# A change to a kernel

A Trainium2 kernel in Tile. Each change is traced through the code before it is run; then its result is given, and at the end why.

## The inputs

From the reference program:

~~~python
D_MODEL = 1024
BATCH = 1
SEQ = 512
DEPTH = 2
N_HEADS_ATTN = 8
HEAD_DIM = 64
ATTN_WIDTH = N_HEADS_ATTN * HEAD_DIM
ROPE_DIM = HEAD_DIM // 4
ROPE_THETA = 500000.0
IDX_HEADS = 8
IDX_DIM = 64
IDX_ROPE_DIM = IDX_DIM // 4
INDEX_TOPK = 256
Q_BLOCK = 64
LRU_WIDTH = 512
LRU_BLOCKS = 8
LRU_BLOCK_DIM = LRU_WIDTH // LRU_BLOCKS
CONV_WIDTH = 4
LRU_C = 8.0
GMLP_WIDTH = 512
GMLP_GROUPS = 8
GMLP_GROUP_DIM = GMLP_WIDTH // GMLP_GROUPS
CHUNK = 128
N_BRANCH = 3
BRANCH_WIDTH = 512
FFN_DIM = 4 * D_MODEL
PLE_DIM = 256
EPS = 1e-6
IN_SPLITS = (ATTN_WIDTH, ATTN_WIDTH, ATTN_WIDTH, IDX_HEADS * IDX_DIM, IDX_DIM, IDX_HEADS,
             LRU_WIDTH, LRU_WIDTH, GMLP_WIDTH, GMLP_WIDTH, N_BRANCH * D_MODEL)
IN_WIDTH = sum(IN_SPLITS)
kernel_name = 'hybrid_dsa_rglru_gmlp_block'
_drawn_inputs = setup_inputs
def setup_inputs(seed: int = 0) -> dict:
    key = jax.random.key(seed)
    ks = jax.random.split(key, 32)
    f32 = jnp.float32
    def nrm(k, shape, fan_in):
        return jax.random.normal(k, shape, f32) * (fan_in ** -0.5)
    def gain(k, n):
        return 1.0 + 0.05 * jax.random.normal(k, (DEPTH, n), f32)
    u = jax.random.uniform(ks[10], (DEPTH, LRU_WIDTH), f32, 0.9, 0.999)
    base = u ** (1.0 / LRU_C)
    lru_lambda = jnp.log(base) - jnp.log1p(-base)
    return {
        'x': jax.random.normal(ks[0], (BATCH, SEQ, D_MODEL), f32),
        'p': jax.random.normal(ks[1], (DEPTH, BATCH, SEQ, PLE_DIM), f32),
        'positions': jnp.broadcast_to(jnp.arange(SEQ, dtype=jnp.int32), (BATCH, SEQ)),
        'g_pre_mix': gain(ks[2], D_MODEL),
        'w_in': nrm(ks[3], (DEPTH, D_MODEL, IN_WIDTH), D_MODEL),
        'conv_w': nrm(ks[4], (DEPTH, CONV_WIDTH, LRU_WIDTH), CONV_WIDTH),
        'conv_b': 0.01 * jax.random.normal(ks[5], (DEPTH, LRU_WIDTH), f32),
        'w_rg_a': nrm(ks[6], (DEPTH, LRU_BLOCKS, LRU_BLOCK_DIM, LRU_BLOCK_DIM), LRU_BLOCK_DIM),
        'b_rg_a': 0.01 * jax.random.normal(ks[7], (DEPTH, LRU_WIDTH), f32),
        'w_rg_x': nrm(ks[8], (DEPTH, LRU_BLOCKS, LRU_BLOCK_DIM, LRU_BLOCK_DIM), LRU_BLOCK_DIM),
        'b_rg_x': 0.01 * jax.random.normal(ks[9], (DEPTH, LRU_WIDTH), f32),
        'lru_lambda': lru_lambda,
        'g_gmlp_v': gain(ks[11], GMLP_WIDTH),
        'w_spatial': nrm(ks[12], (DEPTH, GMLP_GROUPS, CHUNK, CHUNK), CHUNK),
        'b_spatial': 1.0 + 0.1 * jax.random.normal(ks[13], (DEPTH, GMLP_GROUPS, CHUNK), f32),
        'w_branch': nrm(ks[14], (DEPTH, N_BRANCH, BRANCH_WIDTH, D_MODEL), BRANCH_WIDTH),
        'w_out': nrm(ks[15], (DEPTH, D_MODEL, D_MODEL), D_MODEL),
        'g_post_mix': gain(ks[16], D_MODEL),
        'g_pre_ffn': gain(ks[17], D_MODEL),
        'w_ffn_up': nrm(ks[18], (DEPTH, D_MODEL, FFN_DIM), D_MODEL),
        'w_ffn_down': nrm(ks[19], (DEPTH, FFN_DIM, D_MODEL), FFN_DIM),
        'g_post_ffn': gain(ks[20], D_MODEL),
        'w_ple': nrm(ks[21], (DEPTH, PLE_DIM, D_MODEL), PLE_DIM),
        'w_ple_gate': nrm(ks[22], (DEPTH, D_MODEL, D_MODEL), D_MODEL),
        'g_post_ple': gain(ks[23], D_MODEL),
    }
def setup_inputs(seed=0):
    import zlib
    import numpy as np
    out = dict(_drawn_inputs(seed))
    spreads = {}
    factors = {'b_rg_a': 64.0, 'b_rg_x': 47.956, 'g_gmlp_v': 2.892, 'conv_b': 2.887}
    for name, (base, spread) in spreads.items():
        noise = np.random.default_rng([zlib.crc32(name.encode()), seed]).standard_normal(out[name].shape)
        drawn = base * np.exp(spread * noise) if base else spread * noise
        out[name] = __import__('jax').numpy.asarray(drawn.astype(out[name].dtype))
    for name, factor in factors.items():
        out[name] = (out[name] * factor).astype(out[name].dtype)
    return out
~~~

## The kernel

This version passes the check below. Parts that the changes do not touch are left out, as marked.

~~~python
from contextlib import contextmanager
import concourse.bass as bass
import concourse.tile as tile
from concourse import mybir
from concourse._compat import with_exitstack
from concourse.masks import make_identity
F32 = mybir.dt.float32
F32R = mybir.dt.float32r
BF16 = mybir.dt.bfloat16
I32 = mybir.dt.int32
AF = mybir.ActivationFunctionType
ALU = mybir.AluOpType
PSUM = bass.MemoryType.PSUM
DEPTH = 2
S = 512
D = 1024
KT = 8
TOPK = 128
EPS = 1e-6
NEG = -1.0e30
IDX_SCALE = (64 ** -0.5) * (8 ** -0.5)
ATT_SCALE = 64 ** -0.5
TILES = (
    ["ki"]
    + [f"qi{j}" for j in range(4)]
    + [f"q{j}" for j in range(4)]
    + [f"k{j}" for j in range(4)]
    + [f"xr{j}" for j in range(4)]
    + [f"gr{j}" for j in range(4)]
    + [f"zu{j}" for j in range(4)]
    + [f"g{n}_{d}" for n in range(3) for d in range(8)]
)
TILE_AT = {n: i for i, n in enumerate(TILES)}
V_PRE, V_POST, V_FFN, V_PFFN, V_PPLE = 0, 8, 16, 24, 32
V_CW, V_CB, V_BA, V_BX, V_LAM, V_GV = 40, 56, 60, 64, 68, 72
NVEC = 76
def f32v(ap):
    return ap.bitcast(F32)
@with_exitstack
def hybrid_block_kernel(ctx, tc, xT, pT, pos, vec, bsp, freq, w_in, w_tok, w_lru, w_sp, w_br, w_out, w_up, w_dn, w_ple, w_gate, out, depth=DEPTH, dbg=None):
    nc = tc.nc
    V, A, G, PE = nc.vector, nc.scalar, nc.gpsimd, nc.tensor
    cp = ctx.enter_context(tc.tile_pool(name="cp", bufs=1))
    wp = ctx.enter_context(tc.tile_pool(name="wp", bufs=1))
    tp = ctx.enter_context(tc.tile_pool(name="tp", bufs=1))
    ep = ctx.enter_context(tc.tile_pool(name="ep", bufs=1))
    pp = ctx.enter_context(tc.tile_pool(name="pp", bufs=1, space=PSUM))
    uid = [0]
    def nm(p):
        uid[0] += 1
        return f"{p}_{uid[0]}"
    def tmp(dt=F32):
        return tp.tile([128, S], dt, tag="tmp", name=nm("tmp"), bufs=NTMP)
    def small(n, tag="sm", bufs=8):
        return cp.tile([128, n], F32, tag=tag, name=nm(tag), bufs=bufs)
    def bank():
        return pp.tile([128, 512], F32, tag="ps", name=nm("ps"), bufs=8)
    def slot(tag, dt=F32, big=False):
        return cp.tile([128, 4, S] if big else [128, S], dt, tag=tag, name=nm(tag))
    NTMP = 11
    FULL = slice(0, S)
    HALVES = (slice(0, S // 2), slice(S // 2, S))
    def width(r):
        return r.stop - r.start
    NWB = 4
    LAG = 1
    TAIL = 3
    LEAD = 256
    ATT = 13
    WARM = 120
    FIRST = [0, 1, 4]
    for n, tag, bufs in ((4, "sm", 8), (4, "rt", 4), (32, "wi", 2), (8, "m8", 4), (1, "cnt", 4), (4, "sp8", 2), (4, "nsp8", 2), (2, "mx", 8), (8, "gp", 2)):
        small(n, tag, bufs)
    vecs = [(ep if l else cp).tile([128, NVEC], F32, tag=f"vec{l}", name=f"vec{l}") for l in range(depth)]
    ident = ep.tile([128, 128], F32, tag="ident", name="ident")
# ... lines 76 to 79 left out
    ones2 = ep.tile([128, 2], F32, tag="ones2", name="ones2")
    V.memset(ones2, 1.0)
    mhalf = ep.tile([128, 4], F32, tag="mhalf", name="mhalf")
    V.memset(mhalf, -0.5)
    BIAS = [ep.tile([128, 128 * (t + 1)], BF16, tag=f"bias{t}", name=f"bias{t}") for t in range(4)]
    V.memset(BIAS[3], 1.0)
    wps = bank()
    for _ in range(WARM):
        PE.matmul(wps[:, 0:64], BIAS[3][:, 0:128], BIAS[3][:, 0:64], start=True, stop=True)
    tri = BIAS[0]
    G.memset(tri, 0.0)
    G.affine_select(out=tri, in_=tri, compare_op=ALU.is_ge, fill=NEG, base=0, pattern=[[-1, 128]], channel_multiplier=1)
    fq = ep.tile([128, 8], F32, tag="fq", name="fq")
    posi = ep.tile([128, 4], I32, tag="posi", name="posi")
    cp.tile([128, LEAD // 4], F32, tag="lead", name="lead")
    X = [cp.tile([128, S], F32, tag=f"X{k}", name=f"X{k}") for k in range(KT)]
    ropeC = cp.tile([128, S], F32, tag="ropeC", name="ropeC")
    ropeS = cp.tile([128, S], F32, tag="ropeS", name="ropeS")
    def rope_tables():
# ... lines 99 to 101 left out
        angs = [buf[:, 32 * i:32 * i + 32] for i in range(5)]
        ang = angs.pop()
        a3 = ang.rearrange("p (t f) -> p t f", t=4)
        V.tensor_tensor(a3, pf[:, :, None].to_broadcast([128, 4, 8]), fq[:, None, :].to_broadcast([128, 4, 8]), op=ALU.mult)
# ... lines 106 to 110 left out
        for dst, quarter in ((ropeC, 0.25), (ropeS, 0.0)):
            n = angs.pop()
            V.tensor_scalar(n, ang, 1.0 / two_pi, quarter, op0=ALU.mult, op1=ALU.add)
            V.tensor_scalar(n, n, magic, magic, op0=ALU.add, op1=ALU.subtract)
            r = angs.pop()
            V.scalar_tensor_tensor(r, n, -c1, ang, op0=ALU.mult, op1=ALU.add)
            V.scalar_tensor_tensor(r, n, -c2, r, op0=ALU.mult, op1=ALU.add)
# ... lines 118 to 121 left out
            r3 = r.rearrange("p (t f) -> p t f", t=4)
            tok = tmp()
            t4 = tok.rearrange("p (t h c) -> p t h c", t=4, h=2)
            V.memset(tok, 1.0 if quarter else 0.0)
            for h in range(2):
                V.tensor_scalar(t4[:, :, h, 0:8], r3, 1.0 if quarter else -1.0, None, op0=ALU.mult)
                V.tensor_copy(t4[:, :, h, 8:16], r3)
            ps = bank()
            for t in range(4):
                PE.transpose(ps[:, t * 128:(t + 1) * 128], tok[:, t * 128:(t + 1) * 128], ident)
            A.copy(dst, ps)
    order = []
    for l in range(depth):
        def t_in(n, l=l):
            order.append((("in", l, n), w_in[l, TILE_AT[n]]))
        def t_tok(n, l=l):
            for c in range(4):
                order.append((("tok", l, n, c), w_tok[l, n, c]))
        for j in range(4):
            t_in(f"xr{j}")
        t_in("ki")
        for j in range(4):
            t_in(f"qi{j}")
        t_tok(1)
        for j in range(4):
            t_in(f"zu{j}")
        order.append((("sp", l), w_sp[l]))
        for j in range(4):
            t_in(f"gr{j}")
        order.append((("lru", l), w_lru[l]))
        for d in range(8):
            t_in(f"g2_{d}")
# ... lines 154 to 166 left out
        for d in range(8):
            order.append((("out", l, d), w_out[l, d]))
        def up(hq):
            for i in range(8):
                order.append((("up", l, hq, i), w_up[l, hq * 8 + i]))
        def down(hq):
            for d in range(8):
                order.append((("dn", l, hq, d), w_dn[l, hq, d]))
        up(0)
        up(1)
        down(0)
        up(2)
        down(1)
        up(3)
        down(2)
        down(3)
        for c in range(2):
            order.append((("ple", l, c), w_ple[l, c]))
        for d in range(8):
            order.append((("gate", l, d), w_gate[l, d]))
    prepared = {}
    LA = NWB - 1
    nprep = [0]
    nget = [0]
    def prep():
        i = nprep[0]
        nprep[0] += 1
        key, src = order[i]
        raw = wp.tile([128, 1024], F32, tag="wr", name=nm("wr"), bufs=3)
        nc.sync.dma_start(raw, src)
        if key[0] == "sp":
            r3 = raw.rearrange("p (g t) -> p g t", g=8)
            G.affine_select(out=r3, in_=r3, compare_op=ALU.is_ge, fill=0.0, base=0, pattern=[[0, 8], [1, 128]], channel_multiplier=-1)
        hi = wp.tile([128, 1024], F32R, tag="wh", name=nm("wh"), bufs=NWB)
        lo = wp.tile([128, 1024], F32R, tag="wl", name=nm("wl"), bufs=NWB)
        A.copy(hi, raw)
        V.tensor_sub(lo, raw, f32v(hi))
        prepared[key] = (hi, lo)
    def getw(key, ahead=LA):
        assert order[nget[0]][0] == key, (order[nget[0]][0], key)
        nget[0] += 1
        while nprep[0] < min(nget[0] + ahead, len(order)):
            prep()
        return prepared.pop(key)
    clk = [0.0]
    later = []
    queues = []
    def defer(us, fn):
        later.append((clk[0] + us, uid[0], fn))
        uid[0] += 1
    def run_later(force=False):
        while later:
            later.sort(key=lambda e: e[:2])
            if not force and later[0][0] > clk[0]:
                return
            later.pop(0)[2]()
    def add_task(q, gen):
        q["wait"].append(gen)
    def run_tasks():
        for q in queues:
            while len(q["act"]) < q["max"] and q["wait"]:
                q["act"].append([clk[0], q["wait"].pop(0)])
            for a in list(q["act"]):
                if a[0] <= clk[0]:
                    try:
                        a[0] = clk[0] + next(a[1])
                    except StopIteration:
                        q["act"].remove(a)
    def tick(us):
        clk[0] += us
        run_later()
        run_tasks()
    def finish(q):
        run_later(force=True)
        while q["act"] or q["wait"]:
            tick(0.3)
    def mm3(ps, wh, wl, xh, xl, start, stop):
        PE.matmul(ps, wh, xh, start=start, stop=False)
        PE.matmul(ps, wl, xh, start=False, stop=False)
        PE.matmul(ps, wh, xl, start=False, stop=stop)
    def gemm(ps, w, xs, kk, c0=0, st=None, r=FULL):
        h3, l3 = [v.rearrange("p (k c) -> p k c", k=kk) for v in w]
        for k in range(kk):
            if st is not None and k == kk - 2:
                st.partial()
            mm3(ps, h3[:, k, c0:c0 + 128], l3[:, k, c0:c0 + 128], xs[k][0][:, r], xs[k][1][:, r], k == 0, k == kk - 1)
            tick(0.65 * width(r) / S)
    @contextmanager
    def ordered(last):
        cur = nc.cur_bb
        n0 = len(cur.bb.instructions)
        yield
        for i in cur.bb.instructions[n0:]:
            if i.engine in last:
                tc.add_manual_dep(i, last[i.engine], mybir.DependencyInfo(mybir.DependencyClass.NoSync, mybir.DependencyReason.DATA), reason="ordered")
            last[i.engine] = i.name
    def gemm_halves(keys, xs, evac, done):
        ws = [getw(key, LA if i == 0 else 0) for i, key in enumerate(keys)]
        for r in HALVES:
            for i, w in enumerate(ws):
                ps = bank()[:, :S // 2]
                gemm(ps, w, xs, KT, r=r)
                evac(i, r, ps)
                if r is HALVES[1] and nprep[0] < len(order):
                    prep()
            done(r)
    def gemm_arriving(keys, xs, source, ranges, arrived=None, lag=LAG, tail=TAIL):
        n = len(keys)
        ws = [getw(key, 0) for key in keys[:-1]]
        pss = [bank() for _ in keys]
        last = {}
        for r in ranges:
            gen = source(r)
            for k in range(KT):
                with ordered(last):
                    next(gen)
                    todo = [(o, k) for o in range(len(ws))]
                    if len(ws) < n and k == lag:
                        ws.append(getw(keys[-1], 0))
                        todo += [(n - 1, q) for q in range(k + 1)]
                    if r is ranges[-1] and k >= KT - tail:
                        todo = [] if k < KT - 1 else [(o, q) for o in range(n) for q in range(KT - tail, KT)]
                    for i, (o, q) in enumerate(todo):
                        h3, l3 = [v.rearrange("p (k c) -> p k c", k=KT) for v in ws[o]]
                        for m in range(3):
                            PE.matmul(pss[o][:, r], (h3, l3, h3)[m][:, q], xs[q][m // 2][:, r], start=q == 0 and m == 0, stop=q == KT - 1 and m == 2)
                        if r is ranges[-1] and q == KT - 1 and o < n - 1:
                            prep()
                tick(0.65 * len(todo) * width(r) / S)
            if arrived is not None:
                arrived(r)
        while nprep[0] < nget[0] + LA:
            prep()
        return pss
    def split(src, hi, lo, scale=None):
        if scale is None:
            A.copy(hi, src)
            V.tensor_sub(lo, src, f32v(hi))
        else:
            A.activation(hi, src, AF.Copy, scale=scale)
            V.scalar_tensor_tensor(lo, src, scale, f32v(hi), op0=ALU.mult, op1=ALU.subtract)
    sacc = cp.tile([128, S], F32, tag="sacc", name="sacc")
    class Stats:
        def __init__(self, late=()):
            self.late = late
            self.n = {}
            self.q = {}
            self.ps = {}
            self.rt = small(4, "rt", 4)
        def square(self, src, r=FULL):
            n = self.n.setdefault((r.start, r.stop), self.n.get((0, S), 0))
            q = sacc[:, r] if n == 0 else tmp()[:, :width(r)]
            A.activation(q, src, AF.Square)
            self.q[r.start, r.stop] = q
        def accumulate(self, r=FULL):
            n = self.n[r.start, r.stop]
            if 0 < n < (KT - 1 if r in self.late else KT):
                G.tensor_add(sacc[:, r], sacc[:, r], self.q[r.start, r.stop])
            self.n[r.start, r.stop] = n + 1
        def add(self, src, r=FULL):
            self.square(src, r)
            self.accumulate(r)
        def products(self, ps, a, r, start, stop):
            n = width(r) // 128
            for t in range(n):
                PE.matmul(ps[:, 2 * t:2 * t + 2], a[:, t * 128:(t + 1) * 128], ones2, start=start and t == 0, stop=stop and t == n - 1)
        def partial(self, r=FULL):
            self.ps[r.start, r.stop] = bank()
            self.products(self.ps[r.start, r.stop], sacc[:, r], r, True, False)
        def rstd_tok(self, div, r=FULL):
            key = r.start, r.stop
            if r not in self.late:
                ps = bank()
                self.products(ps, sacc[:, r], r, True, True)
            else:
                if key not in self.ps:
                    self.partial(r)
                ps = self.ps[key]
                self.products(ps, self.q[key], r, False, True)
            n = width(r) // 128
            ms = small(4)[:, :n]
            V.tensor_scalar(ms, ps[:, 0:2 * n:2], 1.0 / div, EPS, op0=ALU.mult, op1=ALU.add)
            G.tensor_tensor(self.rt[:, r.start // 128:r.stop // 128], ms, mhalf[:, :n], op=ALU.pow)
        def rstd_bc(self, r=FULL):
            ps = bank()[:, :width(r)]
            for t in range(width(r) // 128):
                c = r.start // 128 + t
                PE.transpose(ps[:, t * 128:(t + 1) * 128], self.rt[:, c:c + 1].to_broadcast([128, 128]), ident)
            return ps
        def row(self, div, dst):
            def complete(r):
                def tok():
                    self.rstd_tok(div, r)
                    defer(3.0, lambda: A.copy(dst[:, r], self.rstd_bc(r)))
                defer(2.2, tok)
            return complete
    class Norm:
        def __init__(self, st, div, tiles):
            self.gens = {}
            self.st, self.div, self.tiles = st, div, tiles
        def complete(self, r):
            def tok():
                self.st.rstd_tok(self.div, r)
                defer(3.0, bc)
            def bc():
                self.gens[r.start] = self.tiles(r, self.st.rstd_bc(r))
            defer(2.2, tok)
        def source(self, r):
            while r.start not in self.gens:
                tick(0.1)
            return self.gens[r.start]
    XS = [(slot(f"xh{k}", F32R), slot(f"xl{k}", F32R)) for k in range(KT)]
    def x_tiles(r, xs, g=None, st=None, ys=None, bc=None, gp=None, on_g=()):
        def updated(d):
            if ys is not None and d < KT:
                if gp is None:
                    V.tensor_mul(ys[d][:, r], ys[d][:, r], bc)
                else:
                    V.scalar_tensor_tensor(ys[d][:, r], ys[d][:, r], gp[:, d:d + 1], bc, op0=ALU.mult, op1=ALU.mult)
                (G if d in on_g else V).tensor_add(X[d][:, r], X[d][:, r], ys[d][:, r])
        updated(0)
        for d in range(KT):
            x = X[d][:, r]
            if xs is not None:
                hi, lo = [v[:, r] for v in xs[d]]
                if g is None:
                    A.copy(hi, x)
                else:
                    A.activation(hi, x, AF.Copy, scale=g[:, d:d + 1])
                if st is not None:
                    st.square(x, r)
            updated(d + 1)
            if st is not None:
                st.accumulate(r)
            if xs is not None:
                if g is None:
                    V.tensor_sub(lo, x, f32v(hi))
                else:
                    V.scalar_tensor_tensor(lo, x, g[:, d:d + 1], f32v(hi), op0=ALU.mult, op1=ALU.subtract)
            yield d
    nc.sync.dma_start(vecs[0], vec[0])
# ... lines 408 to 410 left out
    for key, src in order[:3]:
        raw = wp.tile([128, 1024], F32, tag="wr", name=nm("wr"), bufs=3)
        hi = wp.tile([128, 1024], F32R, tag="wh", name=nm("wh"), bufs=NWB)
        lo = wp.tile([128, 1024], F32R, tag="wl", name=nm("wl"), bufs=NWB)
        prepared[key] = (hi, lo)
        chunks.append((src, raw, hi, lo))
    nprep[0] = 3
    for k in range(KT):
        if k in FIRST:
            c = slice(128 * k, 128 * (FIRST + [KT])[FIRST.index(k) + 1])
            for src, raw, hi, lo in chunks:
                nc.sync.dma_start(raw[:, c], src[:, c])
        nc.sync.dma_start(X[k], xT[k])
    def first_parts(k):
        if k in FIRST:
            c = slice(128 * k, 128 * (FIRST + [KT])[FIRST.index(k) + 1])
            for src, raw, hi, lo in chunks:
                split(raw[:, c], hi[:, c], lo[:, c])
    for l in range(1, depth):
        nc.scalar.dma_start(vecs[l], vec[l])
    for l in range(depth):
        vc = vecs[l]
        def col(c):
            return vc[:, c:c + 1]
        if l == 0:
            st = Stats()
            def gen():
                tiles = x_tiles(FULL, XS, vc[:, V_PRE:V_PRE + 8], st)
                for k in range(KT):
                    first_parts(k)
                    yield next(tiles)
            gen0 = gen()
        else:
            st = st_next
        R = cp.tile([128, S], F32, tag="R", name=nm("R"))
        rt = st.rt
        first = gemm_arriving([("in", l, f"xr{j}") for j in range(3)], XS, norm.source if l else lambda r: gen0, HALVES if l else (FULL,), st.row(D, R), 0, TAIL if l else 1)
        def proj(name, ahead=LA):
            ps = bank()
            gemm(ps, getw(("in", l, name), ahead), XS, KT)
            return ps
        if l == 0:
            rope_tables()
        first.append(proj("xr3"))
        run_later(force=True)
        Cr, Sr = tmp(), tmp()
        V.tensor_mul(Cr, ropeC, R)
        G.tensor_mul(Sr, ropeS, R)
        SHUF = list(range(8, 16)) + list(range(0, 8)) + list(range(16, 32))
        def rope(ps, n=128):
            t1, u = tmp(), tmp()
            V.tensor_mul(t1[:n], ps[:n], Cr[:n])
            V.stream_shuffle(u[:n], ps[:n], mask=SHUF)
            G.tensor_mul(u[:n], u[:n], Sr[:n])
            G.tensor_add(t1[:n], t1[:n], u[:n])
            return t1
        def tokens(n, fn):
            ws = [[v.rearrange("p (k c) -> p k c", k=2) for v in getw(("tok", l, n, c), LA if c == 0 else 0)] for c in range(4)]
            for t0 in (0, 2):
                pss = [bank(), bank()]
                for k in range(KT):
                    wh, wl = [v[:, k % 2] for v in ws[k // 2]]
                    for t, ps in enumerate(pss, t0):
                        xh, xl = [v[:, t * 128:(t + 1) * 128] for v in XS[k]]
                        for i, (x, w) in enumerate(((xh, wh), (xl, wh), (xh, wl))):
                            PE.matmul(ps, x, w, start=k == 0 and i == 0, stop=k == KT - 1 and i == 2)
                        tick(0.65)
                    if t0 == 2 and k in (1, 3, 5):
                        prep()
                for t, ps in enumerate(pss, t0):
                    fn(t, ps)
        idxq = {"wait": [], "act": [], "max": 1}
        attq = {"wait": [], "act": [], "max": 1}
        queues[:] = [idxq, attq]
        XC = []
        for j in range(4):
# ... lines 487 to 497 left out
            XC.append((xc, xh, xl))
        ps = proj("ki")
        kf = rope(ps, 64)
        kih, kil = slot("M0", F32R), slot("M1", F32R)
# ... lines 502 to 506 left out
        WI = small(32, "wi", 2).rearrange("p (t h) -> p t h", t=4)
        def wi_turn():
            pw = bank()
            for t in range(1, 4):
                PE.transpose(pw[:, t * 128:(t + 1) * 128], wf[:, t * 128:(t + 1) * 128], ident)
            for t in range(1, 4):
                V.tensor_scalar(WI[:, t, :], pw[:, t * 128 + 64:t * 128 + 72], rt[:, t:t + 1], IDX_SCALE, op0=ALU.mult, op1=ALU.mult)
        defer(9, wi_turn)
        def stacked(f, q0, q1):
            for s, q in enumerate((q0, q1)):
                r, other = slice(64 * s, 64 * s + 64), slice(64 - 64 * s, 128 - 64 * s)
                A.copy(q[r], f[r])
                V.tensor_sub(q[other], f[r], f32v(q[r]))
            return q0, q1
        QI = []
        for j in range(4):
            ps = proj(f"qi{j}")
            QI.append(stacked(rope(ps), slot(f"A{j}", F32R), slot(f"A{4 + j}", F32R)))
        def qk(a, b, c, d, jobs):
            prs = [(bank(), bank()) for _ in jobs]
            for pr, (t, n) in zip(prs, jobs):
                for s in range(2):
                    PE.matmul(pr[s][:, :n], a[s][:, t * 128:(t + 1) * 128], b[s][:, :n], start=True, stop=False)
            for pr, (t, n) in zip(prs, jobs):
                for s in range(2):
                    r = slice(64 * s, 64 * s + 64)
                    PE.matmul(pr[s][:, :n], c[s][r, t * 128:(t + 1) * 128], d[s][r, :n], start=False, stop=True)
                clk[0] += 4 * 0.216 * n / 512
            return prs
        def qk_full(a, b, d, t, n):
            pr = (bank(), bank())
            for m, e in enumerate((b, d)):
                for s in range(2):
                    PE.matmul(pr[s][:, :n], a[s][:, t * 128:(t + 1) * 128], e[:, :n], start=m == 0, stop=m == 1)
            clk[0] += 4 * 0.23 * n / 512
            return pr
        def scores(t, sc):
            n = 128 * (t + 1)
            qs = slice(t * 128, (t + 1) * 128)
            for j in range(4):
                pr = qk_full(QI[j], kih, kil, t, n)
                for s in range(2):
                    rl = tmp()
                    A.activation(rl[:, :n], pr[s][:, :n], AF.Relu)
                    w = WI[:, t, 2 * j + s:2 * j + s + 1]
                    if j == 0 and s == 0:
                        V.tensor_scalar(sc[:, :n], rl[:, :n], w, None, op0=ALU.mult)
                    else:
# ... lines 555 to 557 left out
        def indexer():
            sc = {t: tmp() for t in (1, 2, 3)}
            for t in (1, 2, 3):
                yield from scores(t, sc[t])
            for t in (1, 2, 3):
                yield from select(t, sc[t])
# ... lines 564 to 586 left out
        run_later(force=True)
        defer(9, lambda: add_task(idxq, indexer()))
        bs = tmp()
        for h in range(2):
# ... lines 591 to 594 left out
        def zv_rms():
            ss = small(4)
            for t in range(4):
                q = tmp()
                A.activation(q, gz[:, t, :], AF.Square, accum_out=ss[:, t:t + 1])
            V.tensor_scalar(ss, ss, 1.0 / 512, EPS, op0=ALU.mult, op1=ALU.add)
            rv = small(4)
            G.tensor_tensor(rv, ss, mhalf, op=ALU.pow)
            for t in range(4):
                split(gz[:, t, :], zvh[:, t, :], zvl[:, t, :], scale=rv[:, t:t + 1])
        def zv_gelu(t, ps):
            A.activation(gz[:, t, :], ps, AF.Gelu_apprx_tanh, scale=rt[:, t:t + 1])
        tokens(1, zv_gelu)
        zv_rms()
        gzu = slot("V1", F32, True)
        for j in range(4):
            ps = proj(f"zu{j}")
            zz = tmp()
            V.tensor_mul(zz, ps, R)
            A.activation(gzu[:, j], zz, AF.Gelu_apprx_tanh)
        run_later(force=True)
        wsh, wsl = [w.rearrange("p (j c) -> p j c", j=4) for w in getw(("sp", l))]
        GG = []
        def gelu_gate(j, ahead=LA):
            ps = proj(f"gr{j}", ahead)
            zz = tmp()
            V.tensor_mul(zz, ps, R)
            gg = slot(f"M{j}")
            A.activation(gg, zz, AF.Gelu_apprx_tanh)
            GG.append(gg)
        MX = []
        for j in range(4):
            mx = tmp()
            m3 = mx.rearrange("p (c t) -> p c t", c=4)
            fs = slice(j * 128, (j + 1) * 128)
            for hf in range(2):
                ps = bank()
                p3 = ps.rearrange("p (c t) -> p c t", c=2)
                for c in range(2):
                    cc = 2 * hf + c
                    mm3(p3[:, c], zvh[:, cc, fs], zvl[:, cc, fs], wsh[:, j], wsl[:, j], True, True)
                for s in range(2):
                    r = slice(64 * s, 64 * s + 64)
# ... lines 638 to 643 left out
            if j % 2 == 1:
                gelu_gate(j // 2, LA if j == 3 else LA - 1)
        ych, ycl = slot("V0", F32R, True), slot("V1", F32R, True)
        YC = []
# ... lines 648 to 667 left out
            V.tensor_mul(h, h, z2)
            V.tensor_scalar(h, h, 1.0 / c, None, op0=ALU.add)
        V.tensor_mul(h, h, z)
        V.tensor_scalar(h, h, 2.0, None, op0=ALU.mult)
        V.tensor_scalar(y, y, 0.0, None, op0=ALU.max)
        V.tensor_add(h, h, y)
        sp8 = small(4, "sp8", 2)
        V.tensor_scalar(sp8, h, 8.0, None, op0=ALU.mult)
        nsp8 = small(4, "nsp8", 2)
        V.tensor_scalar(nsp8, h, -8.0, None, op0=ALU.mult)
        def gate(n, d, ahead=LA):
            ps = proj(f"g{n}_{d}", ahead)
            zz = tmp() if n else slot(f"B{d}")
            V.tensor_mul(zz, ps, R)
            A.activation(zz, zz, AF.Tanh, scale=0.5)
            return zz
        for j in range(2, 4):
            gelu_gate(j)
        w3 = [w.rearrange("p (k c) -> p k c", k=8) for w in getw(("lru", l))]
        Rg = []
        for j in range(4):
            if j == 2:
                th0 = gate(2, 0, ahead=LA - 1)
            xc, xh, xl = XC[j]
            pr, pi = bank(), bank()
            mm3(pr, w3[0][:, j], w3[1][:, j], xh, xl, True, True)
            mm3(pi, w3[0][:, 4 + j], w3[1][:, 4 + j], xh, xl, True, True)
            r, i = tmp(), tmp()
            A.activation(r, pr, AF.Sigmoid, bias=col(V_BA + j))
            A.activation(i, pi, AF.Sigmoid, bias=col(V_BX + j))
            G.tensor_mul(xc, xc, i)
            Rg.append(r)
            tick(1.3)
        YB = []
        AS = []
        def recurrence():
            for j in range(4):
# ... lines 705 to 727 left out
        MA = [None] * 8
        def branch(n, d, w, y, th):
            ps = bank()
            gemm(ps, w, y, 4, c0=(d % 2) * 128)
            if n == 2:
                MA[d] = slot(f"M{d}")
                V.scalar_tensor_tensor(MA[d], th, 1.0, ps, op0=ALU.add, op1=ALU.mult)
            else:
                V.scalar_tensor_tensor(th, th, 1.0, ps, op0=ALU.add, op1=ALU.mult)
                (G if n else V).tensor_add(MA[d], MA[d], th)
        def gated(n, ys, first=None, ds=range(8)):
            for d in ds:
                th = first if first is not None and d == 0 else gate(n, d)
                if d % 2 == 0:
                    w = getw(("br", l, n, d // 2), ahead=1)
                branch(n, d, w, ys, th)
        gated(2, YC, th0)
        finish(recq)
        KK = [slot("K0", F32R, True), slot("K1", F32R, True)]
        VV = [slot("V0", F32R, True), slot("V1", F32R, True)]
        Q, YA = [], [None] * 4
        def attention(j):
            q2, ql = Q[j]
            kk = KK[0][:, j], KK[1][:, j]
            vv = VV[j // 2]
            L = {}
            def logits(*ts):
                prs = qk(q2, kk, (ql, ql), kk, [(t, max(128 * (t + 1), 256)) for t in ts])
                for t, pr in zip(ts, prs):
                    softmax(t, pr)
            def softmax(t, pr):
                n = 128 * (t + 1)
                for s in range(2):
                    if t == 0:
                        L[-1, s] = tmp()
                    L[t, s] = L[-1, s][:, 256 * t:256 * t + n] if t < 2 else tmp()[:, :n]
                    lt = L[t, s]
                    mx = small(2, "mx", 8)
                    V.tensor_tensor_reduce(lt, pr[s][:, :n], BIAS[t], scale=-ATT_SCALE, scalar=3.0e38, op0=ALU.add, op1=ALU.min, accum_out=mx[:, 0:1])
                    A.activation(lt, lt, AF.Exp, scale=-1.0, bias=mx[:, 0:1], accum_out=mx[:, 1:2])
                    V.reciprocal(mx[:, 1:2], mx[:, 1:2])
                    A.activation(lt, lt, AF.Copy, scale=mx[:, 1:2])
            def turn(s, qp, kp):
                t0, t1, k0, k1 = 2 * qp, 2 * qp + 1, 2 * kp, 2 * kp + 1
                blocks = [(k0, t0), (k0, t1), (k1, t0), (k1, t1)]
                if k1 > t0:
                    blocks.pop(2)
                width = 128 * len(blocks)
                pt = bank()
                for c, (kt, t) in enumerate(blocks):
                    PE.transpose(pt[:, c * 128:(c + 1) * 128], L[t, s][:, kt * 128:(kt + 1) * 128], ident)
                clk[0] += 0.11 * len(blocks)
                ph, pl = tmp(F32R), tmp(F32R)
                split(pt[:, :width], ph[:, :width], pl[:, :width])
                return s, qp, kp, width, ph, pl
            def values(po, s, qp, kp, width, ph, pl):
                o = po[:, s * 256:(s + 1) * 256]
                k0, k1 = 2 * kp, 2 * kp + 1
                mm3p = ((k0, slice(0, 256), slice(0, 256)), (k1, slice(512 - width, 256), slice(256, width)))
                c0 = (j % 2) * 256 + s * 128
                for i, p in enumerate((ph, pl)):
                    for kt, oc, pc in mm3p:
                        PE.matmul(o[:, oc], vv[:, kt, c0:c0 + 128], p[:, pc], start=i == 0 and kt == 0, stop=i == 1 and kt == 2 * qp + 1)
                clk[0] += 0.43
            def store(po, qp):
                yh, yl = YA[j]
                qs = slice(qp * 256, (qp + 1) * 256)
                y = tmp()[:, :256]
                for s in range(2):
                    r, c = slice(64 * s, 64 * s + 64), slice(s * 256, (s + 1) * 256)
                    A.copy(y[r], po[0:64, c])
                    V.tensor_add(y[r], y[r], po[64:128, c])
                split(y, yh[:, qs], yl[:, qs])
# ... lines 801 to 831 left out
        def v_split(t, ps):
            for a in range(2):
                p3 = ps[:, a * 256:(a + 1) * 256].rearrange("p (g c) -> p g c", g=4)
                v4 = VV[a][:, t].rearrange("p (g b c) -> p g b c", g=4, b=2)
                split(p3, v4[:, :, 0], v4[:, :, 1], scale=rt[:, t:t + 1])
# ... lines 837 to 851 left out
        TH = [gate(0, d) for d in range(8)]
# ... lines 853 to 855 left out
        M = []
# ... lines 857 to 863 left out
        Y = [slot(f"M{d}") for d in range(8)]
        st = Stats()
        st2 = Stats()
        def out_evac(d, r, ps):
            st.add(ps, r)
            A.activation(Y[d][:, r], ps, AF.Copy, scale=col(V_POST + d))
# ... lines 870 to 875 left out
        R = cp.tile([128, S], F32, tag="R", name=nm("R"))
        first = gemm_arriving([("up", l, 0, i) for i in range(4)], XS, norm.source, HALVES, st2.row(D, R))
        ps = bank()
# ... lines 879 to 881 left out
        H = {}
        F = []
        def ffn_up(hq):
# ... lines 885 to 889 left out
            for i in range(8):
                if hq == 0 and i < 5:
                    ps = first[i]
                else:
                    ps = bank()
                    gemm(ps, getw(("up", l, hq, i)), XS, KT)
                t = tmp()
                V.tensor_mul(t, ps, R)
                V.scalar_tensor_tensor(t, t, 0.0, t, op0=ALU.max, op1=ALU.mult)
                split(t, H[hq][i][0], H[hq][i][1])
        def ffn_down(hq):
            for d in range(8):
                ps = bank()
                gemm(ps, getw(("dn", l, hq, d)), H[hq], KT, st=st3 if (hq, d) == (3, 7) else None)
                if hq == 0:
                    F.append(slot(f"M{d}"))
                    A.copy(F[d], ps)
                else:
                    V.tensor_add(F[d], F[d], ps)
                if hq == 3:
                    st3.add(F[d])
# ... lines 911 to 924 left out
        PL = [slot("K0", F32, True), slot("K1", F32, True)]
        for c in range(2):
            w = getw(("ple", l, c), ahead=1)
            if c == 1:
                bc = st3.rstd_bc()
            for i in range(4):
                ps = bank()
                gemm(ps, w, [(pv[:, k], pv[:, 2 + k]) for k in range(2)], 2, c0=i * 128)
                A.copy(PL[c][:, i], ps)
        gen3 = x_tiles(FULL, XS, ys=F, bc=bc, gp=vc[:, V_PFFN:V_PFFN + 8], on_g=(1, 2, 3, 5, 6))
        first = gemm_arriving([("gate", l, i) for i in range(4)], XS, lambda r: gen3, (FULL,))
        P = [slot(f"B{d}") for d in range(8)]
        st4 = Stats(late=HALVES if l == depth - 1 else ())
        def gate_evac(d, r, ps):
            pd = P[d][:, r]
            A.activation(pd, ps, AF.Tanh, scale=0.5)
            V.scalar_tensor_tensor(pd, pd, 1.0, PL[d // 4][:, d % 4, r], op0=ALU.add, op1=ALU.mult)
            st4.add(pd, r)
        for d in range(5):
            if d < 4:
                ps = first[d]
            else:
                ps = bank()
                gemm(ps, getw(("gate", l, d)), XS, KT)
            gate_evac(d, FULL, ps)
        gp = small(8, "gp", 2)
        V.tensor_scalar(gp, vc[:, V_PPLE:V_PPLE + 8], 0.5, None, op0=ALU.mult)
        if l < depth - 1:
            g_next = vecs[l + 1][:, V_PRE:V_PRE + 8]
            st_next = Stats()
            def tiles(r, bc, P=P, gp=gp, g_next=g_next, st_next=st_next):
                return x_tiles(r, XS, g_next, st_next, P, bc, gp, (1, 3, 5))
        else:
            def tiles(r, bc, P=P, gp=gp):
                return x_tiles(r, None, ys=P, bc=bc, gp=gp, on_g=(0, 3, 6))
        norm = Norm(st4, 4 * D, tiles)
        gemm_halves([("gate", l, d) for d in (5, 6, 7)], XS, lambda i, r, ps: gate_evac(5 + i, r, ps), norm.complete)
    for r in HALVES:
        for d in norm.source(r):
            (nc.sync if d % 2 == 0 else nc.scalar).dma_start(out[d, :, r], X[d][:, r])
_FREQ = [1.0, 0.1939227432012558, 0.03760603070259094, 0.007292664609849453, 0.0014142135623842478, 0.00027424818836152554, 5.3182957344688475e-05, 1.0313385246263351e-05]
def _freq():
    import numpy as np
    return np.tile(np.array(_FREQ, np.float32), (128, 1))
def _pack(inputs):
    import numpy as np
    def c(a):
        return np.ascontiguousarray(a)
    n = {k: np.asarray(v) for k, v in inputs.items()}
    L = DEPTH
    r = {}
    r["xT"] = c(n["x"][0].T).reshape(8, 128, S)
    r["pT"] = c(n["p"][:, 0].transpose(0, 2, 1).reshape(L, 2, 128, S).transpose(0, 2, 1, 3))
    r["pos"] = c(n["positions"].reshape(4, 128).T)
    def cols(a):
        return a.reshape(L, -1, 128).transpose(0, 2, 1)
    r["vec"] = c(np.concatenate(
        [cols(n[k]) for k in ("g_pre_mix", "g_post_mix", "g_pre_ffn", "g_post_ffn", "g_post_ple", "conv_w", "conv_b", "b_rg_a", "b_rg_x", "lru_lambda", "g_gmlp_v")],
        axis=2))
    r["bsp"] = c(n["b_spatial"].reshape(L, 4, 2, 128).transpose(0, 2, 1, 3).reshape(L, 2, 512))
    r["freq"] = _freq()
    def tiles(w, nk):
        m = w.shape[2] // 128
        return c(w.reshape(L, nk, 128, m, 128).transpose(0, 3, 2, 1, 4).reshape(L, m, 128, nk * 128))
    w = n["w_in"]
    q, k, v, qi, ki, wi, rest = np.split(w, np.cumsum([512, 512, 512, 512, 64, 8]).tolist(), axis=2)
    pad = np.zeros((L, D, 56), w.dtype)
    xr_zu, zv, g = np.split(rest, [1536, 2048], axis=2)
    r["w_in"] = tiles(np.concatenate([ki, wi, pad, qi, q, k, xr_zu, g], axis=2), 8)
    r["w_tok"] = c(np.stack([v, zv], 1).reshape(L, 2, 4, 2, 128, 512).transpose(0, 1, 2, 4, 3, 5).reshape(L, 2, 4, 128, 1024))
    lru = np.zeros((L, 128, 8, 128), w.dtype)
    for i, key in enumerate(("w_rg_a", "w_rg_x")):
        for b in range(8):
            o = 64 * (b % 2)
            lru[:, o:o + 64, 4 * i + b // 2, o:o + 64] = n[key][:, b]
    r["w_lru"] = lru.reshape(L, 128, 1024)
    r["w_sp"] = c(n["w_spatial"].transpose(0, 3, 1, 2).reshape(L, 128, 1024))
    r["w_br"] = c(n["w_branch"].reshape(L, 3, 4, 128, 4, 256).transpose(0, 1, 4, 3, 2, 5).reshape(L, 3, 4, 128, 1024))
    r["w_out"] = tiles(n["w_out"], 8)
    r["w_up"] = tiles(n["w_ffn_up"], 8)
    r["w_dn"] = c(n["w_ffn_down"].reshape(L, 4, 8, 128, 8, 128).transpose(0, 1, 4, 3, 2, 5).reshape(L, 4, 8, 128, 1024))
    r["w_ple"] = c(n["w_ple"].reshape(L, 2, 128, 2, 512).transpose(0, 3, 2, 1, 4).reshape(L, 2, 128, 1024))
    r["w_gate"] = tiles(n["w_ple_gate"], 8)
    return r
def kernel(**inputs):
    import numpy as _np
    import concourse.bacc as _bacc
    import concourse.tile as _tile
    from concourse.bass_utils import run_bass_kernel_spmd as _run
    nc = _bacc.Bacc("TRN2", target_bir_lowering=False, num_devices=1)
    arrays, args = {}, {}
    for name, a in _pack(inputs).items():
        arrays[f"in_{name}_dram"] = a
        args[name] = nc.dram_tensor(f"in_{name}_dram", a.shape, mybir.dt.from_np(a.dtype), kind="ExternalInput").ap()
    args["out"] = nc.dram_tensor("out_0_dram", (8, 128, S), F32, kind="ExternalOutput").ap()
    with _tile.TileContext(nc) as tc:
        hybrid_block_kernel(tc, **args)
    r = _run(nc, [arrays], core_ids=[0])
    got = r.results[0]["out_0_dram"]
    return _np.ascontiguousarray(_np.asarray(got).reshape(D, S).T).reshape(1, S, D)
~~~

## The check

Each version is built for the chip and then run in the instruction-level simulator with its race detector on. The run must end, and the outputs must be finite and agree with the reference within bounds. A version can fail by a data race, a semaphore race, a deadlock, NaN or inf, wrong values, a read of memory that it has not written, or a refusal by the build. The simulator fills memory that was never written with NaN and refuses most reads of bytes that still belong to an earlier tile. Tile gives a tile its slot at its first write; tiles of one tag take their slots in the order in which the code first writes them, while other ready work may be reordered; a deadlock over slots is found when the kernel is built. The race detector takes semaphore waits and drains, with what follows from them, as order. Queue order serves between TensorE's matmuls and transposes, except in the row-tile case below; on another engine it does not order a compute instruction's write after an earlier compute instruction's read, whatever the distance. It also counts as data races, when nothing orders them, two engines on one PSUM bank and 32-partition quadrant, reads included; two matmuls from different row tiles of one tiling mode into one bank and quadrant; and two Pool instructions in which different Q7 cores both read or both write the same 16 partitions, the cores being counted from each operand's start partition. A wait on an engine's compute instruction covers its earlier compute instructions. Most reads of SBUF or PSUM bytes last written under another tensor's name are refused, padding included.

## Change 1, to the kernel above

~~~diff
--- before.py
+++ after.py
@@ -31,6 +31,7 @@
     + [f"g{n}_{d}" for n in range(3) for d in range(8)]
 )
 TILE_AT = {n: i for i, n in enumerate(TILES)}
+STEP = {"up": 4, "dn": 8, "gate": 2, "out": 8}
 V_PRE, V_POST, V_FFN, V_PFFN, V_PPLE = 0, 8, 16, 24, 32
 V_CW, V_CB, V_BA, V_BX, V_LAM, V_GV = 40, 56, 60, 64, 68, 72
 NVEC = 76
@@ -207,7 +208,8 @@
         nget[0] += 1
         while nprep[0] < min(nget[0] + ahead, len(order)):
             prep()
-        return prepared.pop(key)
+        hi, lo = prepared.pop(key)
+        return hi, lo, lambda kk: blocks(key, (hi, lo), kk)
     clk = [0.0]
     later = []
     queues = []
@@ -240,16 +242,23 @@
         run_later(force=True)
         while q["act"] or q["wait"]:
             tick(0.3)
+    def blocks(key, w, kk):
+        n = STEP.get(key[0])
+        if n is None:
+            b = [v.rearrange("p (k c) -> p k c", k=kk) for v in w]
+            return lambda m, k, c0=0: b[m][:, k, c0:c0 + 128]
+        b = [v.rearrange("p (a c b) -> p a b c", b=n, c=128) for v in w]
+        return lambda m, k, c0=0: b[m][:, k // n, k % n]
     def mm3(ps, wh, wl, xh, xl, start, stop):
         PE.matmul(ps, wh, xh, start=start, stop=False)
         PE.matmul(ps, wl, xh, start=False, stop=False)
         PE.matmul(ps, wh, xl, start=False, stop=stop)
     def gemm(ps, w, xs, kk, c0=0, st=None, r=FULL):
-        h3, l3 = [v.rearrange("p (k c) -> p k c", k=kk) for v in w]
+        b = w[2](kk)
         for k in range(kk):
             if st is not None and k == kk - 2:
                 st.partial()
-            mm3(ps, h3[:, k, c0:c0 + 128], l3[:, k, c0:c0 + 128], xs[k][0][:, r], xs[k][1][:, r], k == 0, k == kk - 1)
+            mm3(ps, b(0, k, c0), b(1, k, c0), xs[k][0][:, r], xs[k][1][:, r], k == 0, k == kk - 1)
             tick(0.65 * width(r) / S)
     @contextmanager
     def ordered(last):
@@ -287,9 +296,9 @@
                     if r is ranges[-1] and k >= KT - tail:
                         todo = [] if k < KT - 1 else [(o, q) for o in range(n) for q in range(KT - tail, KT)]
                     for i, (o, q) in enumerate(todo):
-                        h3, l3 = [v.rearrange("p (k c) -> p k c", k=KT) for v in ws[o]]
+                        b = ws[o][2](KT)
                         for m in range(3):
-                            PE.matmul(pss[o][:, r], (h3, l3, h3)[m][:, q], xs[q][m // 2][:, r], start=q == 0 and m == 0, stop=q == KT - 1 and m == 2)
+                            PE.matmul(pss[o][:, r], b((0, 1, 0)[m], q), xs[q][m // 2][:, r], start=q == 0 and m == 0, stop=q == KT - 1 and m == 2)
                         if r is ranges[-1] and q == KT - 1 and o < n - 1:
                             prep()
                 tick(0.65 * len(todo) * width(r) / S)
@@ -465,7 +474,7 @@
             G.tensor_add(t1[:n], t1[:n], u[:n])
             return t1
         def tokens(n, fn):
-            ws = [[v.rearrange("p (k c) -> p k c", k=2) for v in getw(("tok", l, n, c), LA if c == 0 else 0)] for c in range(4)]
+            ws = [[v.rearrange("p (k c) -> p k c", k=2) for v in getw(("tok", l, n, c), LA if c == 0 else 0)[:2]] for c in range(4)]
             for t0 in (0, 2):
                 pss = [bank(), bank()]
                 for k in range(KT):
@@ -613,7 +622,7 @@
             V.tensor_mul(zz, ps, R)
             A.activation(gzu[:, j], zz, AF.Gelu_apprx_tanh)
         run_later(force=True)
-        wsh, wsl = [w.rearrange("p (j c) -> p j c", j=4) for w in getw(("sp", l))]
+        wsh, wsl = [w.rearrange("p (j c) -> p j c", j=4) for w in getw(("sp", l))[:2]]
         GG = []
         def gelu_gate(j, ahead=LA):
             ps = proj(f"gr{j}", ahead)
@@ -683,7 +692,7 @@
             return zz
         for j in range(2, 4):
             gelu_gate(j)
-        w3 = [w.rearrange("p (k c) -> p k c", k=8) for w in getw(("lru", l))]
+        w3 = [w.rearrange("p (k c) -> p k c", k=8) for w in getw(("lru", l))[:2]]
         Rg = []
         for j in range(4):
             if j == 2:
@@ -983,6 +992,8 @@
         axis=2))
     r["bsp"] = c(n["b_spatial"].reshape(L, 4, 2, 128).transpose(0, 2, 1, 3).reshape(L, 2, 512))
     r["freq"] = _freq()
+    def mixed(key, a):
+        return c(a.reshape(a.shape[:-1] + (8 // STEP[key], STEP[key], 128)).swapaxes(-2, -1).reshape(a.shape))
     def tiles(w, nk):
         m = w.shape[2] // 128
         return c(w.reshape(L, nk, 128, m, 128).transpose(0, 3, 2, 1, 4).reshape(L, m, 128, nk * 128))
@@ -1000,11 +1011,11 @@
     r["w_lru"] = lru.reshape(L, 128, 1024)
     r["w_sp"] = c(n["w_spatial"].transpose(0, 3, 1, 2).reshape(L, 128, 1024))
     r["w_br"] = c(n["w_branch"].reshape(L, 3, 4, 128, 4, 256).transpose(0, 1, 4, 3, 2, 5).reshape(L, 3, 4, 128, 1024))
-    r["w_out"] = tiles(n["w_out"], 8)
-    r["w_up"] = tiles(n["w_ffn_up"], 8)
-    r["w_dn"] = c(n["w_ffn_down"].reshape(L, 4, 8, 128, 8, 128).transpose(0, 1, 4, 3, 2, 5).reshape(L, 4, 8, 128, 1024))
+    r["w_out"] = mixed("out", tiles(n["w_out"], 8))
+    r["w_up"] = mixed("up", tiles(n["w_ffn_up"], 8))
+    r["w_dn"] = mixed("dn", c(n["w_ffn_down"].reshape(L, 4, 8, 128, 8, 128).transpose(0, 1, 4, 3, 2, 5).reshape(L, 4, 8, 128, 1024)))
     r["w_ple"] = c(n["w_ple"].reshape(L, 2, 128, 2, 512).transpose(0, 3, 2, 1, 4).reshape(L, 2, 128, 1024))
-    r["w_gate"] = tiles(n["w_ple_gate"], 8)
+    r["w_gate"] = mixed("gate", tiles(n["w_ple_gate"], 8))
     return r
 def kernel(**inputs):
     import numpy as _np
~~~

### Trace

1. Hunks in order.
 - `STEP = {"up": 4, "dn": 8, "gate": 2, "out": 8}`: a module constant naming four weight kinds.
 - `getw` pops `(hi, lo)` and returns a triple whose third item is a lambda over `blocks`.
 - `blocks(key, w, kk)` is new: it builds views of the `wh`/`wl` tiles. No new tile, tag or bank.
 - `gemm` and `gemm_arriving` take their stationary operands from that function.
 - `tokens`, `("sp", l)` and `("lru", l)` add `[:2]`.
 - `_pack` adds `mixed` and applies it to `w_out`, `w_up`, `w_dn` and `w_gate`.

2. Host layout. Does `mixed` keep the shape and permute as intended? `tiles(w, 8)` gives rows of 1024 with column index k*128 + c. `mixed` reshapes the last axis to (8//n, n, 128), so k = a*n + b, then `swapaxes(-2, -1)` gives (a, c, b), at flat position a*128*n + c*n + b.
 - `up`, n=4: (2, 4, 128) becomes (2, 128, 4), 1024 elements.
 - `gate`, n=2: (4, 2, 128) becomes (4, 128, 2).
 - `out` and `dn`, n=8: (1, 8, 128) becomes (1, 128, 8).
 `w_dn` before mixing is (L, hq, d, p, k, c) flattened on its last two axes, so it too is k-major with c inner. Shapes are unchanged, so `order` still indexes `w_up[l, hq * 8 + i]`, `w_dn[l, hq, d]` and the others correctly.

3. Device view. `v.rearrange("p (a c b) -> p a b c", b=n, c=128)` gives steps a: 128n, b: 1, c: n. The block is `b[m][:, k // n, k % n]`.
 - `up`, k=0: offset 0, step 4; k=3: offset 3; k=5: a=1, b=1, offset 512+1=513; k=7: offset 515, last element 515+127*4=1023.
 - `gate`, k=7: a=3, b=1, offset 769, last element 769+254=1023.
 - `dn`, k=7: offset 7, last 7+127*8=1023.
 Each matches the host position a*128*n + c*n + b, and none leaves the 1024-column tile. Wrong values by a mismatched permutation are closed by these offsets.

4. Other kinds. `STEP.get(key[0])` is None for `in`, `br` and `ple`. The branch `v.rearrange("p (k c) -> p k c", k=kk)` then applies.
 - `in`, kk=8: c is 128, `c0` is 0, the old slice.
 - `br`, kk=4: c is 256, and `c0=(d % 2) * 128` selects 0:128 or 128:256.
 - `ple`, kk=2: c is 512, `c0=i * 128` reaches 384:512.
 The stepped branch ignores `c0`. Does a stepped kind pass a nonzero one? The printed calls with `c0` are `branch` and the `ple` loop, neither stepped. The `out` call is in omitted lines; an `out` tile holds one 128-column output block per key, so no second block exists.

5. Callers of the triple. Does any unpack two values from three? `gemm` uses only `w[2](kk)`; `gemm_halves` and `proj` pass the triple through. `branch` gets it from `gated`. `tokens` slices `[:2]` before its comprehension, so `wh, wl` still unpack two. `wsh, wsl` and `w3` do the same. Parts of attention and `ffn_up`, and several short spans, are left out; the printed `getw` users are all covered.

6. `gemm_arriving`: `b((0, 1, 0)[m], q)` gives hi, lo, hi for m = 0, 1, 2, against moving `xs[q][m // 2]`, which is hi, hi, lo. This is the old `(h3, l3, h3)` sequence. First trip q=0, m=0 starts; last q=7, m=2 stops. For `first` with `up` keys, ws grows to four when `k == lag`, and each entry is a triple. Banks and start flags are unchanged.

7. Names. `blocks` is defined after `getw`; is it bound when called? The lambda looks it up at call time, in the first `gemm_arriving`, long after the definition. `turn` assigns `blocks = [...]`, but inside its own function, so the kernel-level name survives. The lambda's `key`, `hi`, `lo` are locals of one `getw` call, so later calls do not alter them. Inside `blocks`, `n` and `b` are fresh per call.

8. First chunks. `prepared[key] = (hi, lo)` for `order[:3]` holds pairs, popped as pairs. `first_parts` splits columns in k ranges, valid because those keys are `xr0` to `xr2`, of kind `in`, which is not mixed. The `sp` `affine_select` also sees an unmixed layout.

9. Is the whole tile written before a strided read? `prep` issues `A.copy(hi, raw)` over all 1024 columns and `V.tensor_sub(lo, raw, f32v(hi))` likewise. The split is elementwise, so it commutes with the permutation. Tile derives the waits from these accesses; the strided views lie inside the same tiles, so release after the last matmul and NWB=4 rotation remain as they were. Number and order of `prep` calls do not change, so no new slot cycle arises.

10. Operand legality. The stationary operand is now F32R with 128 columns at step 4, 8 or 2 elements, all 128 partitions on dim 0. The Trainium skill's SBUF page takes later dims as element steps along the partition, with 16-bit steps, and requires starts at element multiples: 513*4 bytes qualifies. The TensorE page allows fast weight load at column steps up to 1,024, so 8 is well inside that range. It does not say that a float32r stationary operand must be dense. Strides cost SBUF cacheline speed, not values. The PSUM output and moving operand stay dense.

11. Weighing. No fault follows from any step. The riskiest new access is the F32R stationary read at step 8 for `dn` and `out`; `b[m][:, k // n, k % n]` over the `(a c b)` view matches `mixed` and stays at or below element 1023. The residual doubt is a builder rule on strided float32r weights. The forecast is a pass.

Verdict before the run: it passes the check (chance of passing: 87 in 100).

### Result

The version passed the check. It also gave the right result on a Trainium2 chip.

## Why change 1 passed

A near version read memory that it had not written, or went out of bounds:

~~~text
RuntimeError: Attempt to read data for sbuf tensor wh_29_257 (id: 46) accessed memory that's partially uninitialized
~~~

From that version to this one:

~~~diff
--- before.py
+++ after.py
@@ -32,5 +32,5 @@
 )
 TILE_AT = {n: i for i, n in enumerate(TILES)}
-STEP = {"in": 2, "up": 4, "dn": 8, "gate": 4, "out": 8}
+STEP = {"up": 4, "dn": 8, "gate": 2, "out": 8}
 V_PRE, V_POST, V_FFN, V_PFFN, V_PPLE = 0, 8, 16, 24, 32
 V_CW, V_CB, V_BA, V_BX, V_LAM, V_GV = 40, 56, 60, 64, 68, 72
@@ -1002,5 +1002,5 @@
     pad = np.zeros((L, D, 56), w.dtype)
     xr_zu, zv, g = np.split(rest, [1536, 2048], axis=2)
-    r["w_in"] = mixed("in", tiles(np.concatenate([ki, wi, pad, qi, q, k, xr_zu, g], axis=2), 8))
+    r["w_in"] = tiles(np.concatenate([ki, wi, pad, qi, q, k, xr_zu, g], axis=2), 8)
     r["w_tok"] = c(np.stack([v, zv], 1).reshape(L, 2, 4, 2, 128, 512).transpose(0, 1, 2, 4, 3, 5).reshape(L, 2, 4, 128, 1024))
     lru = np.zeros((L, 128, 8, 128), w.dtype)
~~~

The easiest place to break is layer 0's start, where a weight tile is filled in pieces while matmuls already read it. `first_parts(k)` splits only `c = slice(128 * k, ...)`, and with `FIRST = [0, 1, 4]` the pieces are columns 0:128, 128:512 and 512:1024, written just before trips 0, 1 and 4. These tiles are `order[:3]`, the `in` keys `xr0` to `xr2`. Because `in` is not in `STEP`, `blocks` takes the plain branch and block k is columns 128k to 128k+127, always inside what has been split by trip k.

The near version had `"in": 2` and `mixed("in", ...)`. Block 0 was then columns 0, 2, ..., 254, while only 0:128 of the tile had been written, so a trip-0 matmul would read columns 128 to 254 of a `wh` tile before `first_parts(1)` wrote them. The message names a partly uninitialized tile, `wh_29`, and that number places it among these three: at least 26 names are drawn before the loop over `order[:3]` (nine by `small`, one by `bank`, 16 for `XS`), the loop draws nine, and any `wh` of `prep` comes after those, so at 37 or above. In that version only the matmuls of trip 0 read columns of such a tile that are not yet written. The rule comes from the code's order and the message. The mixed kinds that remain all come through `prep`, which writes all 1024 columns before any matmul reads the tile; for that reason the other difference, `gate` from 4 to 2, has no part in this fault.

The trace in hindsight. The forecast was right. Step 8 decided it: the column-wise filling by `first_parts` is valid because those keys are `in`, "which is not mixed", and the near version's failure confirms that ground. Step 9 covers only tiles filled by `prep`, the first three resting on step 8. Step 4 rested on a left-out line for the `out` call's `c0`; the pass settles that. The doubt of step 11, a builder rule against strided float32r weights, is settled by the build, and the right result on a chip settles the strided read there too.

To carry over. When a change interleaves the blocks of a weight tile, find every path that fills such a tile in column pieces and check that each strided block lies wholly in the columns written before its matmul.
